# A change to a kernel

A Trainium2 kernel in raw Bass. Each change is traced through the code before it is run; then its result is given, and at the end why.

## The inputs

From the reference program:

~~~python
D_MODEL = 1024
BATCH = 1
SEQ = 1024
DEPTH = 2
GRID_W = 64
CTX_LEN = 256
NORM_EPS = 1e-6
ROPE_BASE = 10000.0
Q_BLOCK = 128
MLA_HEADS = 6
MLA_Q_RANK = 256
MLA_KV_RANK = 128
MLA_NOPE = 64
MLA_ROPE = 32
MLA_V = 64
MLA_WIDTH = MLA_HEADS * MLA_V
MLA_SCALE = (MLA_NOPE + MLA_ROPE) ** -0.5
SWA_HEADS = 6
SWA_KV_HEADS = 2
SWA_REP = SWA_HEADS // SWA_KV_HEADS
SWA_HEAD_DIM = 64
SWA_WINDOW = 128
SWA_WIDTH = SWA_HEADS * SWA_HEAD_DIM
SWA_SCALE = SWA_HEAD_DIM ** -0.5
CONV_CH = 256
CONV_K = 3
MIX_WIDTH = MLA_WIDTH + SWA_WIDTH + CONV_CH
IN_SPLITS = (MLA_Q_RANK, MLA_KV_RANK, MLA_ROPE, SWA_WIDTH, SWA_KV_HEADS * SWA_HEAD_DIM, SWA_KV_HEADS * SWA_HEAD_DIM, CONV_CH, CONV_CH, CONV_CH)
IN_WIDTH = sum(IN_SPLITS)
N_EXPERTS = 16
EXPERT_FF = 512
EC_CAPACITY_FACTOR = 2
N_MOD = 6
DEPTH_2 = 1
CHUNK = 64
PLE_DIM = 256
ROPE_THETA = 10000.0
GLA_HEADS = 4
GLA_WIDTH = D_MODEL // 2
GLA_DK = GLA_WIDTH // 2 // GLA_HEADS
GLA_DV = GLA_WIDTH // GLA_HEADS
GLA_GATE_RANK = 16
def setup_inputs(seed=0):
    out = dict(first_inputs(seed))
    for name, value in second_inputs(seed + 1).items():
        if name != "x":
            out[name + "_2"] = value
    return out
def setup_inputs(seed=0):
    import zlib
    import numpy as np
    out = dict(_drawn_inputs(seed))
    spreads = {}
    factors = {'norm1_g': 4.116,
     'mla_q_norm_g': 8.0,
     'mla_kv_norm_g': 8.0,
     'swa_sink': 8.0,
     'norm2_g': 4.761,
     'b_a_2': 2.957,
     'lam_q2_2': 8.0,
     'lam_k2_2': 8.0,
     'norm_ple_2': 3.056}
    for name, (base, spread) in spreads.items():
        noise = np.random.default_rng([zlib.crc32(name.encode()), seed]).standard_normal(out[name].shape)
        drawn = base * np.exp(spread * noise) if base else spread * noise
        out[name] = __import__('jax').numpy.asarray(drawn.astype(out[name].dtype))
    for name, factor in factors.items():
        out[name] = (out[name] * factor).astype(out[name].dtype)
    return out
~~~

## The kernel

This version passes the check below. Parts that the changes do not touch are left out, as marked.

~~~python
from contextlib import ExitStack, contextmanager
import math
import numpy as np
import concourse.bass as bass
from concourse import mybir
F32 = mybir.dt.float32
F32R = mybir.dt.float32r
BF16 = mybir.dt.bfloat16
U32 = mybir.dt.uint32
I32 = mybir.dt.int32
ALU = mybir.AluOpType
ACT = mybir.ActivationFunctionType
AX = mybir.AxisListType
P = 128
D = 1024
KD = D // P
NCTX, NLAT = 256, 1024
NT = NCTX + NLAT
TT = NT // P
CT = NCTX // P
# ... lines 21 to 23 left out
CAP_L, CAP_C = 2 * NLAT // NE, 2 * NCTX // NE
# ... lines 25 to 36 left out
ARENA = 50000
SEL0 = ARENA - 160
# ... lines 39 to 44 left out
        self.eng, self.sem, self.n, self.base = eng, sem, 0, 0
# ... lines 46 to 49 left out
class Kernel:
    def __init__(self, nc, ctx, aps, columns):
        self.nc, self.a, self.v = nc, aps, columns
        dram = lambda name, *shape: nc.dram_tensor(name, shape, F32, kind="Internal").ap()
        self.parked = dram("parked", P, KD, NT)
# ... lines 55 to 58 left out
        self.psum = ctx.enter_context(nc.psum_tensor("psum", [P, 8 * 512], F32))
        self.bank = [self.psum[:, 512 * b:512 * (b + 1)] for b in range(8)]
        self.pools = [[ctx.enter_context(nc.semaphore(f"stage{k}_{i}")) for i in range(48)] for k in range(2)]
        self.swdge = [[ctx.enter_context(nc.semaphore(f"rows{l}_{i}")) for i in range(11)] for l in range(LAYERS)]
# ... lines 63 to 66 left out
        self.ones = const("ones", [P, P])
# ... lines 68 to 79 left out
    def at(self, off, *shape, dt=F32):
        n = math.prod(shape)
        assert off + n <= ARENA, (off, shape)
        for r0, r1 in ((XT0, HT0), (HT0, PR0), (PR0, ARENA)):
            if dt == F32 and r0 <= off and off + n <= r1:
                start, size = r0, r1 - r0
                break
        else:
            head = off % 8
            start, size = off - head, head + n
        key = (start, size, dt)
        if dt != F32 or key not in self.tensors:
            name = f"words{start}_{len(self.tensors)}"
            self.tensors[key if dt == F32 else name] = t = self.nc.alloc_sbuf_tensor_at(
                name, [P, size], dt, offset=self.arena_at + 4 * start)
        else:
            t = self.tensors[key]
        v = t[:, off - start:off - start + n]
        if len(shape) == 2:
            v = v.rearrange("p (a b) -> p a b", a=shape[0])
        if len(shape) == 3:
            v = v.rearrange("p (a b c) -> p a b c", a=shape[0], b=shape[1])
        return v
    def part(self, off, *shape):
        return self.at(off, *shape, dt=F32R)
    def keep_busy(self, pe, n, bank=7):
        for _ in range(n):
# ... lines 107 to 109 left out
    def stage(self):
        nc = self.nc
        mine, before = self.pools[self.turn % 2], self.pools[(self.turn + 1) % 2]
        left = list(mine)
# ... lines 114 to 125 left out
def linear(k, M, KT, chunks, w_tile, rhs, evac, engines, wide=P, wring=FREE0, before=None, more=None):
    C = len(chunks)
    ring = k.at(wring, 2, KT * wide)
    with k.stage() as (block, sem):
        loaded, full, free = sem(2), sem(2 * C), sem(2 * C)
        own = {"act": sem(), "dve": sem()}
# ... lines 132 to 189 left out
def pick(T, m, t0, n, rows=slice(0, P)):
# ... lines 191 to 197 left out
class Modulation:
    GROUPS, G = 12, 4
    def __init__(self, k, l, sem, ring, rows, banks, columns, groups, slots=4):
# ... lines 201 to 203 left out
        self.loaded, self.made, self.taken, self.turned, self.own = sem(slots), sem(), sem(), sem(), sem()
# ... lines 205 to 209 left out
    def multiply_one(self, pe, x):
        k, j = self.k, x % self.slots
        pe.wait_ge(self.loaded[j], 16 * (x // self.slots) + 16)
        for kt in range(KD):
            part = slice(32 * (kt % 4), 32 * (kt % 4) + 32)
# ... lines 215 to 235 left out
        at = l * 6 * KD
# ... lines 237 to 247 left out
        self.m, self.first, self.n = m, first, len(m.range)
# ... lines 249 to 316 left out
class Norm:
    def __init__(self, k, sem, src, dst, KT, chunks, gain, shift, at_, width=D, each=False, parts=None,
                 parked=None, banks=range(8)):
        self.k, self.src, self.dst, self.gain, self.shift, self.width = k, src, dst, gain, shift, width
        self.parts, self.parked, self.banks = parts, parked, banks
# ... lines 322 to 327 left out
        self.squared, self.summed, self.own, self.biased, self.rooted, self.scaled = [sem() for _ in range(6)]
        self.hi_set, self.even_set, self.odd_set, self.shifted = [sem() for _ in range(4)]
# ... lines 330 to 351 left out
        for c, (t0, n, kts) in enumerate(work):
# ... lines 353 to 358 left out
        for c, (t0, n, kts) in enumerate(self.work if self.parts else []):
# ... lines 360 to 381 left out
        for c, (t0, n, kts) in enumerate(self.work):
# ... lines 383 to 398 left out
    def begin(self, pe):
# ... lines 400 to 404 left out
class Parts:
    def __init__(self, k, sem, src, KT, chunks, parts):
        self.src, self.KT, self.chunks, self.parts = src, KT, chunks, parts
        self.hi_set, self.even_set, self.odd_set = sem(), sem(), sem()
    def rest(self, eng, c, kt):
        t0, n = self.chunks[c]
# ... lines 411 to 416 left out
        for c, (t0, n) in enumerate(self.chunks):
# ... lines 418 to 420 left out
        for c, (t0, n) in enumerate(self.chunks):
# ... lines 422 to 425 left out
        for c, (t0, n) in enumerate(self.chunks):
            for kt in range(0, self.KT, 2):
                self.rest(dve, c, kt)
    def begin(self, pe):
        pass
def norm(k, src, dst, KT, chunks, gain, shift, at_=FREE0, width=D, each=False):
# ... lines 432 to 438 left out
    def __init__(self, k, sem, src, chunks, gain, parts, ring, r, banks, first=None, width=D, slots=8, place=lambda c, kt: KD * c + kt + 1):
# ... lines 440 to 442 left out
        self.first = first
        self.sums_of, self.linked = 2 if first else 1, None
        self.hi_set, self.lo_set, self.squared, self.paired, self.summed, self.meaned, self.rooted, self.r_set, self.own = [sem() for _ in range(9)]
    def his(self, act, c, kts):
        t0, n = self.chunks[c]
# ... lines 448 to 450 left out
        t0, n = self.chunks[c]
# ... lines 452 to 456 left out
        t0, n = self.chunks[c]
# ... lines 458 to 465 left out
        for c, (t0, n) in enumerate(self.chunks):
# ... lines 467 to 471 left out
        t0, n = self.chunks[c]
# ... lines 473 to 481 left out
        t0, n = self.chunks[c]
        dve.wait_ge(self.summed, KD // 2 * self.sums_of * (c + 1))
        bank = lambda w: self.k.bank[self.banks[self.sums_of * c + w]][:, 0:n]
# ... lines 485 to 497 left out
        t0, n = self.chunks[c]
# ... lines 499 to 503 left out
        t0, n = self.chunks[c]
# ... lines 505 to 603 left out
def split_linear(k, M, KT, chunks, w_tile, x, evac, engines, wring, make=None, before=None, beside=None, whi=None, wide=P):
    C, W = len(chunks), KT * wide
    raw, lo = k.at(wring, 2, W), k.part(wring, 2, W)
    hi = k.part(wring + 2 * W if whi is None else whi, 2, W)
    with k.stage() as (block, sem):
        loaded, full, free = sem(2), sem(2 * C), sem(2 * C)
        w_hi, w_lo, pre = sem(), sem(), sem()
        own = {"act": sem(), "dve": sem()}
# ... lines 612 to 681 left out
CKV, KR, SK, SVT, CQ, SQ, CB, CC, CU = 0, 1, 2, 3, 4, 6, 9, 11, 13
SV0 = FREE0
TAB0 = SV0 + 2 * NT
def prepare(k, l, with_ctx):
    PR = k.at(PR0, 15, NT)
    MIX = k.at(HT0, KD, NT)
    SV = k.at(SV0, NT // P * 2, P)
# ... lines 689 to 695 left out
    with k.stage() as (block, sem):
        ld, swapped, used, tfull, own, z, y = [sem() for _ in range(7)]
# ... lines 698 to 730 left out
        def _(dve):
# ... lines 732 to 746 left out
            for f in range(2):
                dve.wait_ge(z, 2)
                for n, (t0, ln) in enumerate(seq):
# ... lines 750 to 753 left out
                    ins = dve.scalar_tensor_tensor(yy[:, t0:t0 + ln - 1], zz[:, t0 + 1:t0 + ln], taps(2, f),
# ... lines 755 to 757 left out
def window_attention(k, l, with_ctx):
    PR, MIX, SV = k.at(PR0, 15, NT), k.at(HT0, KD, NT), k.at(SV0, NT // P * 2, P)
    sink = k.negsink[:, 6 * l:6 * l + 6]
    prev, nxt, idb = (k.bmask[:, n * P:(n + 1) * P] for n in range(3))
    NB, H, WIDE = NLAT // P, 6, 72
    o = XT0
    keys, klo = k.part(o, 2, NT), k.part(o + 2 * NT, 2, NT)
# ... lines 765 to 771 left out
    pt = k.at(TAB0 + 1280, 2, 5, P)
    mx, nb, es = k.at(o, 64), k.at(o + 64, 64), k.at(o + 128, 2, 8)
    assert o + 144 <= HT0
    blocks = ([(0, c) for c in range(CT)] if with_ctx else []) + [(1, b) for b in range(NB)]
    units = [(kind, b, h) for kind, b in blocks for h in range(H)]
    N = len(units)
# ... lines 778 to 781 left out
    half = lambda g: slice(64 * g, 64 * g + 64)
    sums = lambda n: k.bank[6 + n % 2][:, 0:H * WIDE].rearrange("p (h c) -> p h c", c=WIDE)
    with k.stage() as (block, sem):
        k_hi, k_lo, q_hi, q_lo, s_full, nb_set, p_set, sk_set, own = [sem() for _ in range(9)]
        t_full, pt_a, pt_b, pv_done, args_set, o_out, blank, backed, placed = [sem() for _ in range(9)]
# ... lines 787 to 862 left out
        def _(act):
            def keys_of(n):
                t0, nt = pieces[n]
                for g in range(2):
                    for r in (g, 1 - g):
                        ins = act.activation(keys[half(r), g, t0:t0 + nt], PR[half(g), SK, t0:t0 + nt], ACT.Copy)
                    ins.then_inc(k_hi, 1)
            def queries(n):
# ... lines 871 to 873 left out
                for g in range(2):
                    act.activation(qs[g][half(g), n % 2, :, :], PR[half(g), SQ:SQ + 3, t0:t0 + P], ACT.Copy).then_inc(q_hi, 1)
            def exps(u):
# ... lines 877 to 880 left out
                act.activation(pr[:, u % 2, 0:n], k.psum[:, 1024 * (u % 2):1024 * (u % 2) + n], ACT.Exp,
                               bias=nb[:, u:u + 1], scale=SWA_SCALE).then_inc(p_set, 1)
# ... lines 883 to 891 left out
            for u in range(N):
                if u + 1 < N:
# ... lines 894 to 898 left out
                act.activation(pt[:, u % 2, 0:n, :], k.bank[4][:, 0:n * P].rearrange("p (a b) -> p a b", b=P), ACT.Copy).then_inc(pt_a, 1)
# ... lines 900 to 904 left out
        def _(dve):
            link = Links(dve, own)
            def keys_of(n):
                t0, nt = pieces[n]
                for g in range(2):
                    dve.wait_ge(k_hi, 2 * n + g + 1)
                    dve.tensor_tensor(klo[half(g), g, t0:t0 + nt], PR[half(g), SK, t0:t0 + nt], keys[half(g), g, t0:t0 + nt].bitcast(F32),
                                      ALU.subtract).then_inc(k_lo, 1)
            def queries(n):
                t0 = tokens(*blocks[n])
                for g in range(2):
                    dve.wait_ge(q_hi, 2 * n + g + 1)
                    dve.tensor_tensor(qs[g][half(1 - g), n % 2, :, :], PR[half(g), SQ:SQ + 3, t0:t0 + P],
                                      qs[g][half(g), n % 2, :, :].bitcast(F32), ALU.subtract).then_inc(q_lo, 1)
            def maxima(u):
                h = units[u][2]
                dve.wait_ge(s_full, u + 1)
                n = tiles(u) * P
                link(dve.reduce_max(mx[:, u:u + 1], k.psum[:, 1024 * (u % 2):1024 * (u % 2) + n], AX.X))
                dve.tensor_scalar(nb[:, u:u + 1], mx[:, u:u + 1], -SWA_SCALE, sink[:, h:h + 1], ALU.mult, ALU.min).then_inc(nb_set, 1)
            def arguments(n):
                dve.wait_ge(nb_set, H * (n + 1))
                dve.tensor_tensor(es[:, n % 2, 0:H], nb[:, H * n:H * (n + 1)], sink, ALU.subtract).then_inc(args_set, 1)
            def outputs(n):
                e = es[:, n % 2, 0:H]
                per_head = e.rearrange("p (h a) -> p h a", a=1)
                dve.wait_ge(sk_set, n + 1)
                dve.wait_ge(pv_done, H * (n + 1))
                if n >= 2:
                    dve.wait_ge(backed, n - 1)
                link(dve.tensor_tensor(per_head, sums(n)[:, :, 64:65], per_head, ALU.add))
                link(dve.reciprocal(e, e))
                dve.tensor_tensor(heads[:, n % 2], sums(n)[:, :, 0:64], per_head.to_broadcast([P, H, 64]), ALU.mult).then_inc(o_out, 1)
            def place(n):
                t0 = tokens(*blocks[n])
                dve.wait_ge(backed, n + 1)
                dve.tensor_copy(MIX[:, 3:6, t0:t0 + P], k.bank[6 + n % 2][:, 0:3 * P].rearrange("p (f c) -> p f c", c=P)).then_inc(placed, 1)
# ... lines 942 to 948 left out
            for u in range(N):
                if tiles(u) > 4:
# ... lines 951 to 953 left out
                    dve.tensor_copy(pt[:, u % 2, 4, :], k.bank[5][:, 0:P]).then_inc(pt_b, 1)
                if u + 2 < N:
# ... lines 956 to 958 left out
                if u > H:
                    if u % H == 1:
                        outputs(u // H - 1)
# ... lines 962 to 965 left out
            outputs(N // H - 1)
            place(N // H - 1)
KT0, V0 = PR0 + 6 * NT, PR0 + 12 * NT
MLA_ROW = 96
def latent_projections(k, l, with_ctx):
    PR = k.at(PR0, 15, NT)
    QT, KT, V = k.at(XT0, 6, NT), k.at(KT0, 6, NT), k.at(V0, NT // P * 6, P)
# ... lines 973 to 981 left out
    upto = lambda eng, x: sum(takes(eng, y) for y in range(x + 1))
    with k.stage() as (block, sem):
# ... lines 984 to 1008 left out
        def values(eng, t, bank):
            return copy(eng, V[:, 6 * t:6 * t + 6, 0:64], bank[:, 0:384].rearrange("p (a b) -> p a b", b=64))
        @block.scalar
        def _(act):
            for x, (kind, m, t0, n) in enumerate(items):
                if not takes("act", x):
                    continue
                bank = k.bank[x % 8]
                act.wait_ge(full, x + 1)
                if kind == "k":
                    ins = act.activation(KT[0:64, 2 * m, t0:t0 + n], bank[0:64, 0:n], ACT.Copy)
                elif kind == "q":
                    r = slice(0, 64 if x in rotated else 96)
                    ins = act.activation(QT[r, m, t0:t0 + n], bank[r, 0:n], ACT.Copy)
                    if t0 == latents[0][0]:
                        act.activation(KT[64:96, m, :], PR[64:96, KR, :], ACT.Copy)
                else:
                    ins = values(act, m, bank)
                ins.then_inc(out["act"], 1)
            act.wait_ge(ready, len(rotated))
        @block.vector
        def _(dve):
            for x, (kind, m, t0, n) in enumerate(items):
                if not takes("dve", x):
                    continue
                bank = k.bank[x % 8]
                dve.wait_ge(full, x + 1)
                if kind == "k":
                    dve.tensor_copy(KT[0:64, 2 * m + 1, t0:t0 + n], bank[64:P, 0:n]).then_inc(out["dve"], 1)
                elif kind == "q":
                    y, s = rotated.index(x), slice(t0 - NCTX, t0 - NCTX + n)
                    if y == 0:
                        dve.wait_ge(tab_in, 16)
                    dve.tensor_tensor(QT[64:96, m, t0:t0 + n], bank[64:96, 0:n], table[64:96, s], ALU.mult).then_inc(turned, 1)
                    if y >= 3:
                        dve.wait_ge(ready, y - 2)
                    dve.tensor_tensor(tmp[64:96, y % 3, :], bank[96:P, 0:n], table[96:P, s], ALU.mult).then_inc(out["dve"], 1)
                else:
                    values(dve, m, bank).then_inc(out["dve"], 1)
        @block.gpsimd
        def _(pool):
            pool.memset(V[:, :, 64:P], 1.0).then_inc(ones_set, 1)
            pool.wait_ge(ones_set, 1)
            for y, x in enumerate(rotated):
                kind, m, t0, n = items[x]
                pool.wait_ge(turned, y + 1)
                pool.wait_ge(out["dve"], upto("dve", x))
# ... lines 1056 to 1070 stand in the diff
        units += [(h, NCTX + 512 * g, 512, NT // P) for g in range(2)]
    N = len(units)
    steps = [(u, t) for u in range(N) for t in range(units[u][3])]
    begin = [steps.index((u, 0)) for u in range(N)] + [len(steps)]
    def parts_of(u):
        h, t0, n, keys = units[u]
# ... lines 1077 to 1083 stand in the diff
        return range(u + 1, min(u + 2 if u + 1 < N and units[u + 1][3] > CT else u + 3, N))
    def share(u, t):
        mine = ahead(u)
        if not mine:
            return range(0)
        lo, hi, last = upto[mine[0]], upto[mine[-1] + 1], units[u][3] - 2
        cut = lambda x: lo + min(hi - lo, -(-(hi - lo) * min(x, last) // last))
        return range(cut(t), cut(t + 1))
    ripe = lambda u: max(units[u][3] - 2, 1)
    opening = 2 if with_ctx else 1
# ... lines 1094 to 1100 stand in the diff
            def rough(p):
                u, q, c0, n = pieces[p]
# ... lines 1103 to 1111 stand in the diff
                if u:
                    pe.wait_ge(m_row, u)
                n = units[u][2]
                pe.matmul(k.bank[M_BANK][:, 0:n], k.ones[:, :].bitcast(F32R), flat(spread[:, u % 2, 0:n // P, :]),
                          start=True, stop=True).then_inc(m_full, 1)
            def exact(x):
                u, t = steps[x]
                h, t0, n, keys = units[u]
                if t == 0:
                    pe.wait_ge(m_row, u + 1)
                    pe.wait_ge(lo_set, 2 * h + 2)
                if x >= 2:
                    pe.wait_ge(p_set, x - 1)
                to, key = k.bank[C_BANK[x % 2]][:, 0:n], slice(t * P, (t + 1) * P)
# ... lines 1126 to 1154 stand in the diff
                if h >= 2:
                    act.wait_ge(c_full, begin[first_of[h - 1]])
                first = 0 if with_ctx else NCTX
                act.activation(k_hi[0:96, h % 2, :], KT[0:96, h, :], ACT.Copy).then_inc(hi_set, 1)
                act.activation(q_hi[0:96, h % 2, first:NT], QT[0:96, h, first:NT], ACT.Copy).then_inc(hi_set, 1)
            def shift_row(u):
# ... lines 1161 to 1177 stand in the diff
                if t == ripe(u) and u + 1 < N:
# ... lines 1179 to 1201 stand in the diff
                    if cuts > 1:
                        link(dve.reduce_max(mx[:, u % 3, 0:queries], pm[:, u % 3, 0:queries, 0:cuts], AX.X))
                    m = mx[:, u % 3, 0:queries]
                    link(dve.tensor_scalar(m, m if cuts > 1 else pm[:, u % 3, 0:queries, 0], -1.0, None, ALU.mult))
                    if u >= 2:
                        dve.wait_ge(m_full, u - 1)
                    each = lambda v: v.to_broadcast([P, queries, P])
                    dve.tensor_tensor(spread[:, u % 2, 0:queries, :], each(k.ident.rearrange("p (a c) -> p a c", a=1)),
                                      each(m.rearrange("p (q a) -> p q a", a=1)), ALU.mult).then_inc(m_set, 1)
# ... lines 1211 to 1242 stand in the diff
        sp.dma_start(XT, k.a["x"] if l == 0 else k.parked).then_inc(pre, 16)
    chunks = ALL if with_ctx else LAT
    parts = token_parts(k, PR0, HT0)
    rest = lambda sem: BesideTiles(Modulation(k, 0, sem, PR0 + KD * NT, FREE0 + 6 * D, (6,), 7, range(6, 12), slots=2), 1)
    residual(k, KD, KD, chunks, lambda m: tile_of(k.a["w_o"][l], m), parts, lambda m, t0: mod(k, l, 2, m, t0), parked,
             make=lambda sem: Parts(k, sem, MIX, KD, chunks, parts), beside=rest if l == 0 else None)
def mod(k, l, part, m, t0):
    s = 1 if t0 < NCTX else 0
    col = l * 6 * KD + part * KD + m
    return k.mods[:, col, s:s + 1] if isinstance(col, int) else flat(k.mods[:, sl(col), s:s + 1])
def residual(k, M, KT, chunks, w_tile, rhs, gate, before=None, wring=FREE0, make=None, put=None, beside=None):
    XT = k.at(XT0, KD, NT)
    def evac(eng, m, t0, n, bank, link, free, pre):
        if before and isinstance(m, int) and m == 0:
            eng.wait_ge(pre, 16)
        x = pick(XT, m, t0, n)
        g = gate(m, t0) if gate else None
        if g is None:
            eng.tensor_tensor(put(m, t0, n) if put else x, bank[:, 0:n], x, ALU.add).then_inc(free, 1)
        else:
            eng.scalar_tensor_tensor(x, bank[:, 0:n], g, x, ALU.mult, ALU.add).then_inc(free, 1)
    split_linear(k, M, KT, chunks, w_tile, rhs, evac, ["dve"] * len(chunks), wring, make=make, before=before, beside=beside)
def token_parts(k, hi, lo, stride=NT, t1=0):
    h, l = k.part(hi, KD, stride), k.part(lo, KD, NT)
    return (lambda kt, t0, n: h[:, kt, t0 - t1:t0 - t1 + n]), (lambda kt, t0, n: l[:, kt, t0:t0 + n])
def norm_and_park(k, parts, XT, chunks, gain, shift, at_, banks):
    made = {}
    def make(sem):
        made["parked"] = sem()
        made["norm"] = Norm(k, sem, XT, XT, KD, chunks, gain, shift, at_, parts=parts, parked=made["parked"], banks=banks)
        return made["norm"]
    def park(sp, pre):
        t0 = chunks[0][0]
# ... lines 1276 to 1278 left out
def project_in(k, l, with_ctx):
    X, PR, MIX = k.at(XN0, KD, NT), k.at(PR0, 15, NT), k.at(HT0, KD, NT)
    xhi, xlo = k.part(HT0, KD, NT + 2), k.part(XT0, KD, NT + 2)
    col = lambda t: t if t < NCTX else t + 2
    parts = [lambda kt, t0, n, x=x: x[:, kt, col(t0):col(t0) + n] for x in (xhi, xlo)]
    SV = k.at(SV0, NT // P * 2, P)
    o = SV0 + 2 * NT
    r = k.at(o, NT)
    raw, wlo, whi = k.at(o + NT, 2, D), k.part(o + NT, 2, D), k.part(o + NT + 2 * D, 2, D)
    tmp, zeros, bias = k.at(o + NT + 4 * D, NLAT), k.at(SEL0 - D, D), k.at(o + NT + 4 * D + NLAT, 15, 2)
    assert o + NT + 4 * D + NLAT + 30 <= SEL0 - D
# ... lines 1290 to 1301 left out
    first = 0 if with_ctx else NCTX
    q_parts = [(0, NCTX), (NCTX, 512), (NCTX + 512, 512)] if with_ctx else [(NCTX, 512), (NCTX + 512, 512)]
    at = {m: n for n, m in enumerate(order)}
    KV_SUMS, TURN, Q_SUMS = 3, 5, 6
    last = 3 * ((M - 1) % 2) + 2
    acc = k.moe[l] if with_ctx else k.moe[l][NCTX:NT, :]
    shifts = k.mods[:, l * 6 * KD:l * 6 * KD + KD, :]
    with k.stage() as (block, sem):
        loaded, full, free, w_hi, w_lo = sem(2), sem(6), sem(6), sem(), sem()
        ready, shifted, tables_in, parked = sem(), sem(), sem(), sem()
# ... lines 1312 to 1315 left out
        S = Scaled(k, sem, lambda kt, t0, n: X[:, kt, t0:t0 + n], ALL, gain, parts, PR0, r, (6, 7, 6), slots=16,
                   place=lambda c, kt: 2 * kt + c + 1 if c < 2 else 2 * KD + kt + 1)
        @block.sync
        def _(sp):
            for n in range(M):
# ... lines 1321 to 1323 left out
                if n == 1 and l:
                    sp.dma_start(k.parked, X).then_inc(parked, 16)
                if n == 2:
                    sp.wait_ge(S.lo_set, 3 * KD)
# ... lines 1328 to 1330 left out
                    for to, name in ((table, "kr_table"), (cos, "swa_cos"), (sin, "swa_sin")):
                        sp.dma_start(to, k.a[name]).then_inc(tables_in, 16)
        @block.tensor
        def _(pe):
            k.keep_busy(pe, 22)
            def sums(n):
                if n in (KV_SUMS, KV_SUMS + 1):
                    pe.wait_ge(kv_sq, 1)
                    if n == KV_SUMS:
                        for c in (1, 2):
                            t0, nt = ALL[c]
                            pe.matmul(k.bank[5 + c][:, 0:nt], k.ones[:, :], square[:, t0:t0 + nt], start=True, stop=True).then_inc(kv_sum, 1)
                    else:
                        pe.wait_ge(kv_mean, 2)
                        pe.matmul(k.bank[6][:, 0:NCTX], k.ones[:, :], square[:, 0:NCTX], start=True, stop=True).then_inc(kv_sum, 1)
# ... lines 1346 to 1355 left out
                if n in (Q_SUMS, Q_SUMS + 1):
                    pe.wait_ge(q_sq, 2)
                    for c, (t0, nt) in enumerate(q_parts):
                        if (c < 2) != (n == Q_SUMS):
                            continue
# ... lines 1361 to 1364 left out
                        for f, q in enumerate((square, square2)):
                            mm = pe.matmul(k.bank[6 + c % 2][:, 0:nt], k.ones[:, :], q[:, t0:t0 + nt], start=(f == 0), stop=(f == 1))
                        mm.then_inc(q_sum, 1)
            for n in range(M):
# ... lines 1369 to 1372 left out
                for c, (c0, nc) in enumerate(cols[n]):
# ... lines 1374 to 1376 left out
                    for kt in range(KD):
                        if n == 0 and c == 0:
                            pe.wait_ge(S.lo_set, 2 * kt + 2)
                        if n == 0 and c == 1:
                            pe.wait_ge(S.lo_set, 2 * KD + kt + 1)
                        w, out = slice(kt * P, (kt + 1) * P), k.bank[b][:, 0:nc]
                        pe.matmul(out, whi[:, j, w], xhi[:, kt, c0:c0 + nc], start=(kt == 0), stop=False)
                        pe.matmul(out, whi[:, j, w], xlo[:, kt, c0:c0 + nc], start=False, stop=False)
                        mm = pe.matmul(out, wlo[:, j, w], xhi[:, kt, c0:c0 + nc], start=False, stop=(kt == KD - 1))
# ... lines 1386 to 1391 left out
        def _(pool):
# ... lines 1393 to 1395 left out
            t = acc.shape[0] // P
            pool.dma_start(acc.rearrange("(t p) n -> p t n", p=P),
# ... lines 1398 to 1406 left out
            pool.tensor_tensor(MIX[:, 6, first:NT], PR[:, CU, first:NT], PR[:, CB, first:NT], ALU.mult).then_inc(z, 1)
            pool.wait_ge(zeroed, 16)
        @block.scalar
        def _(act):
            def split(n):
# ... lines 1412 to 1414 left out
                act.activation(whi[:, n % 2, :], raw[:, n % 2, :], ACT.Copy).then_inc(w_hi, 1)
# ... lines 1416 to 1422 left out
            def extra(n):
# ... lines 1424 to 1431 left out
                if n == TURN:
                    for g in range(3):
                        act.wait_ge(turned, g + 1)
                        nt = min(4, NT // P - 4 * g)
                        act.activation(SV[:, 8 * g:8 * g + 2 * nt, 0:64], k.bank[6 + g % 2][:, 0:nt * P].rearrange("p (a b) -> p a b", b=64), ACT.Copy).then_inc(own_sv, 1)
# ... lines 1437 to 1464 left out
        def _(dve):
# ... lines 1466 to 1469 left out
            def take(n):
# ... lines 1471 to 1473 left out
                for c, (c0, nc) in enumerate(cols[n]):
# ... lines 1475 to 1485 left out
                    ins = dve.tensor_tensor(PR[:, m, t0:t0 + nc - skip], bank[:, skip:nc], r[:, t0:t0 + nc - skip], ALU.mult)
# ... lines 1487 to 1496 left out
            def turn(m):
                dve.wait_ge(ready, at[m] + 1)
                x = PR[:, m, NCTX:NT]
                for g in range(4):
                    a, b = slice(32 * g, 32 * g + 32), slice(32 * (g ^ 1), 32 * (g ^ 1) + 32)
                    ins = dve.tensor_tensor(tmp[a, :], PR[b, m, NCTX:NT], sin[b, :], ALU.mult)
# ... lines 1503 to 1505 left out
            def convolve(f):
                dve.wait_ge(z, f + 1)
                zz, yy = PR[:, CC + f, :], PR[:, CU + f, :]
                for t0, nt in ([(0, NCTX)] if with_ctx else []) + [(NCTX, NLAT)]:
# ... lines 1510 to 1512 left out
                    ins = dve.scalar_tensor_tensor(yy[:, t0:t0 + nt - 1], zz[:, t0 + 1:t0 + nt], taps(2, f),
# ... lines 1514 to 1582 left out
    with_ctx = l < LAYERS - 1
# ... lines 1584 to 1592 left out
def route(k, l, with_ctx):
    X, Y = k.at(XT0, KD, NT), k.at(HT0, KD, NT)
# ... lines 1595 to 1616 left out
    ROW = (7, 0, 1)
    with k.stage() as (block, sem):
        ld, flip_in, sq_set, wp_set, shb_set, sh_full, sh_out, summed, part_set, folded = [sem() for _ in range(10)]
        meaned, rooted, r_set, y_set, row_full, row_out, added, fold_set = [sem() for _ in range(8)]
        sent = sem(3)
        sub, ex, aff, afft, top, back, own, late, turned = [sem() for _ in range(9)]
# ... lines 1623 to 1626 left out
        def _(sp):
# ... lines 1628 to 1631 left out
            if not with_ctx:
                for j in range(2):
                    if j:
                        sp.wait_ge(row_full, 2 * n)
                    to, w_gu, w_d = k.at(HT0, 2, 12 * 1024)[:, 1 - j, :], k.swdge[l][7 + j], k.swdge[l][9 + j]
# ... lines 1637 to 1640 left out
        def _(pe):
            k.keep_busy(pe, 6)
            def raw(c):
                which, t0, nt = chunks[c]
                for kt in range(KD):
                    part = slice(32 * (kt % 4), 32 * (kt % 4) + 32)
# ... lines 1647 to 1660 left out
            def squares(c, kt, place):
                t0, nt = chunks[c][1:]
                part = slice(32 * place, 32 * place + 32)
                return pe.matmul(k.bank[c][part, 0:nt], counter, Y[:, kt, t0:t0 + nt], start=False, stop=(kt >= 4), skip_group_check=True)
            def fold_part(c):
                which, t0, nt = chunks[c]
                pe.wait_ge(part_set, c + 1)
                for x in range(nt // P):
                    t = t0 // P + x
                    mm = pe.matmul(k.bank[SUM][:, 32 * t:32 * t + 32], parts[:, c, x * P:(x + 1) * P], fold, start=True, stop=True,
                                   skip_group_check=True)
                return mm
            def affinities():
                pe.wait_ge(aff, 1)
                for t in tiles:
                    rr = ctx_rows if t < CT else half_rows[(t - CT) // 4]
                    c0 = (t if t < CT else (t - CT) % 4) * P
# ... lines 1678 to 1864 left out
def experts(k, l, with_ctx):
    ring = k.at(HT0, 2, 12 * 1024)
    o = HT0 + 24 * 1024
    W = SLOTS if with_ctx else CAP_L
# ... lines 1869 to 1881 left out
    acc = k.moe[l]
# ... lines 1883 to 1898 left out
    with k.stage() as (block, sem):
# ... lines 1900 to 1973 left out
        def _(pe):
            k.keep_busy(pe, 70 if with_ctx else 16)
            def transposes(e, i, j, steady):
# ... lines 1977 to 1979 left out
                for g, (k0, kn) in enumerate(groups):
# ... lines 1981 to 1985 left out
                    for kt in range(k0, k0 + kn):
                        c0 = (kt - k0) * W
# ... lines 1988 to 1990 left out
                for g, (k0, kn) in enumerate(groups if with_ctx else []):
                    for kt in range(k0, k0 + kn):
                        c0 = (kt - k0) * W
# ... lines 1994 to 1997 left out
            def body(i, first, last):
                for j in range(2):
# ... lines 2000 to 2018 left out
                    def down(bank, c0, c1, half):
                        for kt in range(4):
                            w0 = 8192 + kt * D + half * 512
                            if thirds:
                                w, to = slice(kt * D + half * 512, kt * D + half * 512 + 512), k.bank[bank][0:CAP_L, :]
# ... lines 2024 to 2126 left out
def combine(k, l, with_ctx):
    XT = k.at(XT0, KD, NT)
    XM, XN = k.at(XM0, KD, NLAT), k.at(XN0, KD, NT)
    R = 8
# ... lines 2131 to 2133 left out
    with k.stage() as (block, sem):
# ... lines 2135 to 2142 left out
        def _(pe):
            k.keep_busy(pe, 9)
            for i in range(len(tiles)):
                pe.wait_ge(loaded[i % R], 16 * (i // R) + 16)
                for q in range(2):
# ... lines 2148 to 2150 left out
                    for f in range(4):
                        c0 = (4 * q + f) * P
# ... lines 2153 to 2155 left out
        def _(dve):
            for i, t in enumerate(tiles):
                tok = t * P
                for q in range(2):
                    n = 2 * i + q
                    dve.wait_ge(full, n + 1)
                    for f in range(4):
                        m = 4 * q + f
                        to = XN[:, m, tok:tok + P] if with_ctx else XM[:, m, tok - NCTX:tok - NCTX + P]
                        ins = dve.scalar_tensor_tensor(to, k.bank[n % 8][:, f * P:(f + 1) * P], mod(k, l, 5, m, tok), XT[:, m, tok:tok + P],
                                                       ALU.mult, ALU.add)
                    ins.then_inc(free, 1)
def second_half(k, l, gain):
    with_ctx = l < LAYERS - 1
    XT, HT = k.at(XT0, KD, NT), k.at(HT0, KD, NT)
# ... lines 2171 to 2174 left out
NCH = NLAT // GC
LT = NLAT // P
DH, DSCALE = 4, 64 ** -0.5
LAM_INIT = 0.8 - 0.6 * math.exp(0.0)
FFT = 22
GQ, GK, GA, GG, DQ, DK, GV, DV = 0, 2, 4, 5, 9, 13, 17, 21
NPROJ = 25
# ... lines 2182 to 2192 left out
def project2(k):
    X, PR = k.at(XM0, KD, NLAT), k.at(PR0, NPROJ, NLAT)
# ... lines 2195 to 2197 left out
    pos, t1, sn, cs = (PR[:, GG + n, :] for n in range(4))
# ... lines 2199 to 2226 left out
        ins = dve.tensor_tensor(PR[:, order[n], 512 * c:512 * c + 512], bank[:, :], r2[:, 512 * c:512 * c + 512], ALU.mult)
# ... lines 2228 to 2323 left out
def linear_attention(k):
    PR, MIX = k.at(PR0, NPROJ, NLAT), k.at(HT0, KD, NT)
    b = decay_sums(k)
    kd, V, qb = k.at(XT0, 2, NLAT), k.at(XT0 + 2048, LT, 512), k.at(XT0 + 6144, 2, NLAT)
# ... lines 2328 to 2339 left out
        ld, vt, vt_a, kt_full, kt_d, s_ready, af, aset, ofull, oout, dsf, own, zer, grown = [sem() for _ in range(14)]
# ... lines 2341 to 2566 left out
def differential_attention(k):
    PR, MIX = k.at(PR0, NPROJ, NLAT), k.at(HT0, KD, NT)
    V, pr = k.at(XT0, LT, 512), k.at(XT0 + 4096, 3, 2, NLAT)
# ... lines 2570 to 2575 left out
    units = [(h, i) for h in range(DH) for i in range(LT)]
    N = len(units)
# ... lines 2578 to 2587 left out
        ld, vt, vt_a, s_full, nbs, ps, own, w2, tfull, t_a, t_d, of, oo = [sem() for _ in range(13)]
# ... lines 2589 to 2801 left out
def feed_up(k):
    X, H = k.at(XF0, KD, NLAT), k.at(PR0, FFT, NLAT)
    o = PR0 + FFT * NLAT
    U, Y = k.at(o, 2, NLAT + 2), k.at(o + 2 * (NLAT + 2), 2, NLAT)
# ... lines 2806 to 2844 left out
    X = k.at(XT0, KD, NT)
# ... lines 2846 to 2851 left out
    total = k.at(o + 4 * D, NLAT)
# ... lines 2853 to 2856 left out
        p_full, gated, sig, mixed_in, added, squared, gathered, t_full, t_mean, t_root, t_inv, scaled = [sem() for _ in range(12)]
# ... lines 2858 to 2863 left out
        early = k.at(o + 4 * D + NLAT, 8)
# ... lines 2865 to 3020 left out
def feed_down(k, load_residual):
    XT, H = k.at(XT0, KD, NT), k.at(PR0, FFT, NLAT)
# ... lines 3023 to 3091 left out
def second_block(k):
    XT, HT, PR, MIX = k.at(XT0, KD, NT), k.at(HT0, KD, NT), k.at(PR0, NPROJ, NLAT), k.at(HT0, KD, NT)
# ... lines 3094 to 3174 left out
    off, at = {}, 0
# ... lines 3176 to 3235 left out
~~~

## The check

Each version is built for the chip and then run in the instruction-level simulator with its race detector on. The run must end, and the outputs must be finite and agree with the reference within bounds. A version can fail by a data race, a semaphore race, a deadlock, NaN or inf, wrong values, a read of memory that it has not written, or a refusal by the build. The simulator fills memory that was never written with NaN and refuses most reads of bytes that still belong to an earlier tile.

## Change 1, to the kernel above

~~~diff
--- before.py
+++ after.py
@@ -1056,15 +1056,15 @@
                 pool.tensor_tensor(QT[64:96, m, t0:t0 + n], QT[64:96, m, t0:t0 + n], tmp[64:96, y % 3, :], ALU.add).then_inc(ready, 1)
 def latent_attention(k, l, with_ctx):
     QT, KT, V, MIX = k.at(XT0, 6, NT), k.at(KT0, 6, NT), k.at(V0, NT // P * 6, P), k.at(HT0, KD, NT)
-    H, R, LAG, ROW = 6, 4, 2, MLA_ROW
+    H, R, LAG, ROW, BATCH = 6, 7, 1, MLA_ROW, 4
     k_hi, k_lo, q_hi = k.part(PR0, 2, NT), k.part(PR0 + 2 * NT, 2, NT), k.part(PR0 + 4 * NT, 2, NT)
     q_lo = k.part(XT0 + 6 * NT, 2, NT)
     o = V0 + 6 * NT
-    pt, rec = k.at(o, R, 512), k.at(o + R * 512, 512)
-    pm, mx = k.at(o + (R + 1) * 512, 3, 4, 4), k.at(o + (R + 1) * 512 + 48, 3, 4)
-    one = k.at(o + (R + 1) * 512 + 64, NT)
-    spread = k.part(o + (R + 1) * 512 + 64 + NT, 2, 4, P)
-    assert o + (R + 1) * 512 + 64 + NT + 8 * P <= SEL0
+    pt, rec, acc = k.at(o, R, 512), k.at(o + R * 512, 512), k.at(o + (R + 1) * 512, 2, 512)
+    o += (R + 3) * 512
+    pm, mx = k.at(o, 3, 4, 4), k.at(o + 48, 3, 4)
+    spread = k.part(o + 64, 2, 4, P)
+    assert o + 64 + 8 * P <= SEL0
     units = []
     for h in range(H):
         units += [(h, 0, NCTX, CT)] if with_ctx else []
@@ -1077,7 +1077,19 @@
         return [(q, c0, min(512, keys * P - c0)) for q in range(n // P) for c0 in range(0, keys * P, 512)]
     pieces = [(u,) + p for u in range(N) for p in parts_of(u)]
     upto = [sum(len(parts_of(v)) for v in range(u)) for u in range(N + 1)]
-    S_BANK, C_BANK, O_BANK, M_BANK = (0, 1, 2), (3, 4), (5, 6), 7
+    S_BANK, D_BANK, C_BANK, O_BANK, M_BANK = (0, 1), 2, (3, 4), (5, 6), 7
+    batches = [(u, t, min(t + BATCH, units[u][3])) for u in range(N) for t in range(0, units[u][3], BATCH)]
+    batch_of = {begin[u] + t: i for i, (u, t0, t1) in enumerate(batches) for t in range(t0, t1)}
+    issued = {begin[u] + t1 - 1 + LAG: i for i, (u, t0, t1) in enumerate(batches)}
+    sums_in = [sum(units[v][3] - 1 for v in range(u)) for u in range(N + 1)]
+    added = lambda x: sums_in[steps[x][0]] + max(steps[x][1], 1)
+    when = []
+    for u in range(N):
+        when.append(max(begin[u + 1] + 2, when[-1] + 4 if when else 0))
+    whole = {when[u]: u for u in range(N)}
+    lower = {when[u] + 1: u for u in range(N)}
+    out_at = {when[u] + 2 + half: (u, half) for u in range(N) for half in range(2)}
+    END = when[-1] + 4
     def ahead(u):
         if units[u][3] <= CT:
             return range(u + 1, u + 1)
@@ -1094,7 +1106,7 @@
     first_of = [min(u for u in range(N) if units[u][0] == h) for h in range(H)]
     with k.stage() as (block, sem):
         hi_set, lo_act, lo_set, one_set, a_full, a_max, m_set, m_full, m_row = [sem() for _ in range(9)]
-        c_full, p_set, d_done, rec_set, o_out, own = [sem() for _ in range(6)]
+        c_full, p_set, d_done, rec_set, o_out, own, summed, den_full, low_set, joined = [sem() for _ in range(10)]
         @block.tensor
         def _(pe):
             k.keep_busy(pe, 5)
@@ -1103,9 +1115,9 @@
                 h, t0 = units[u][:2]
                 if p == upto[first_of[h]]:
                     pe.wait_ge(hi_set, 2 * h + 2)
-                if p >= 3:
-                    pe.wait_ge(a_max, p - 2)
-                pe.matmul(k.bank[S_BANK[p % 3]][:, 0:n], q_hi[0:96, h % 2, t0 + q * P:t0 + (q + 1) * P], k_hi[0:96, h % 2, c0:c0 + n],
+                if p >= 2:
+                    pe.wait_ge(a_max, p - 1)
+                pe.matmul(k.bank[S_BANK[p % 2]][:, 0:n], q_hi[0:96, h % 2, t0 + q * P:t0 + (q + 1) * P], k_hi[0:96, h % 2, c0:c0 + n],
                           start=True, stop=True).then_inc(a_full, 1)
             def shift_rows(u):
                 pe.wait_ge(m_set, u + 1)
@@ -1126,29 +1138,39 @@
                 pe.matmul(to, k_hi[0:ROW + 1, h % 2, key], q_hi[0:ROW + 1, h % 2, t0:t0 + n], start=True, stop=False)
                 pe.matmul(to, k_hi[0:96, h % 2, key], q_lo[0:96, h % 2, t0:t0 + n], start=False, stop=False)
                 pe.matmul(to, k_lo[0:96, h % 2, key], q_hi[0:96, h % 2, t0:t0 + n], start=False, stop=True).then_inc(c_full, 1)
-            def values(x):
-                u, t = steps[x]
+            def values(i):
+                u, first, end = batches[i]
                 h, t0, n, keys = units[u]
-                if t == 0 and u >= 2:
+                if first == 0 and u >= 2:
                     pe.wait_ge(o_out, 2 * (u - 1))
-                pe.wait_ge(p_set, x + 1)
-                pe.matmul(k.bank[O_BANK[u % 2]][:, 0:n], V[:, 6 * t + h, :], pt[:, x % R, 0:n],
-                          start=(t == 0), stop=(t == keys - 1)).then_inc(d_done, 1)
+                pe.wait_ge(p_set, begin[u] + end)
+                for t in range(first, end):
+                    mm = pe.matmul(k.bank[O_BANK[u % 2]][64 * (t % 2):64 * (t % 2) + 64, 0:n], V[:, 6 * t + h, 0:64],
+                                   pt[:, (begin[u] + t) % R, 0:n], start=(t < 2), stop=(t >= keys - 2), skip_group_check=True)
+                mm.then_inc(d_done, 1)
+            def denominators(u):
+                n = units[u][2]
+                pe.wait_ge(summed, sums_in[u + 1])
+                if u:
+                    pe.wait_ge(rec_set, 2 * u)
+                pe.matmul(k.bank[D_BANK][:, 0:n], k.ones[:, :], acc[:, u % 2, 0:n], start=True, stop=True).then_inc(den_full, 1)
             for p in range(upto[opening]):
                 rough(p)
-            pe.wait_ge(one_set, 1)
+            pe.wait_ge(one_set, 2)
             shift_rows(0)
-            for x in range(len(steps)):
-                u, t = steps[x]
-                exact(x)
-                for p in share(u, t):
-                    rough(p)
-                if t == ripe(u) and u + 1 < N:
-                    shift_rows(u + 1)
-                if x >= LAG:
-                    values(x - LAG)
-            for x in range(len(steps) - LAG, len(steps)):
-                values(x)
+            for x in range(END):
+                if x < len(steps):
+                    u, t = steps[x]
+                    exact(x)
+                if x in whole:
+                    denominators(whole[x])
+                if x < len(steps):
+                    for p in share(u, t):
+                        rough(p)
+                    if t == ripe(u) and u + 1 < N:
+                        shift_rows(u + 1)
+                if x in issued:
+                    values(issued[x])
         @block.scalar
         def _(act):
             def operands(h):
@@ -1161,17 +1183,24 @@
                 h, t0, n, keys = units[u]
                 act.wait_ge(m_full, u + 1)
                 act.activation(q_hi[ROW:ROW + 1, h % 2, t0:t0 + n], k.bank[M_BANK][ROW:ROW + 1, 0:n], ACT.Copy).then_inc(m_row, 1)
+            def lower_half(u):
+                n = units[u][2]
+                act.wait_ge(den_full, u + 1)
+                act.wait_ge(d_done, batch_of[begin[u + 1] - 1] + 1)
+                act.activation(acc[64:P, u % 2, 0:n], k.bank[O_BANK[u % 2]][0:64, 0:n], ACT.Copy).then_inc(low_set, 1)
             operands(0)
-            for b in range(2):
-                act.wait_ge(one_set, 1)
-                ins = act.activation(k_hi[ROW:ROW + 1, b, :], one[ROW:ROW + 1, :], ACT.Copy)
             shift_row(0)
-            for x in range(len(steps)):
+            for x in range(END):
+                if x in lower:
+                    lower_half(lower[x])
+                if x >= len(steps):
+                    continue
                 u, t = steps[x]
                 h, t0, n, keys = units[u]
                 act.wait_ge(c_full, x + 1)
                 if x >= R:
-                    act.wait_ge(d_done, x - R + 1)
+                    act.wait_ge(d_done, batch_of[x - R] + 1)
+                    act.wait_ge(summed, added(x - R))
                 act.activation(pt[:, x % R, 0:n], k.bank[C_BANK[x % 2]][:, 0:n], ACT.Exp, scale=MLA_SCALE).then_inc(p_set, 1)
                 if x == begin[first_of[h]] and h + 1 < H:
                     operands(h + 1)
@@ -1179,23 +1208,26 @@
                     shift_row(u + 1)
         @block.gpsimd
         def _(pool):
-            pool.memset(one[ROW:ROW + 1, :], 1.0).then_inc(one_set, 1)
-            pool.wait_ge(one_set, 1)
-            for h in range(1, H):
-                first = 0 if with_ctx else NCTX
-                pool.wait_ge(hi_set, 2 * h + 2)
-                if h >= 2:
-                    pool.wait_ge(c_full, begin[first_of[h - 1]])
-                pool.tensor_tensor(k_lo[0:96, h % 2, :], KT[0:96, h, :], k_hi[0:96, h % 2, :].bitcast(F32), ALU.subtract).then_inc(lo_set, 1)
-                pool.tensor_tensor(q_lo[0:96, h % 2, first:NT], QT[0:96, h, first:NT], q_hi[0:96, h % 2, first:NT].bitcast(F32),
-                                   ALU.subtract).then_inc(lo_set, 1)
+            for b in range(2):
+                pool.memset(k_hi[ROW:ROW + 1, b, :].bitcast(F32), 1.0).then_inc(one_set, 1)
+            for x, (u, t) in enumerate(steps):
+                if t == 0:
+                    continue
+                n = units[u][2]
+                pool.wait_ge(p_set, x + 1)
+                if t == 1 and u >= 2:
+                    pool.wait_ge(o_out, 2 * (u - 1))
+                if t > 1:
+                    pool.wait_ge(summed, sums_in[u] + t - 1)
+                total = pt[:, (x - 1) % R, 0:n] if t == 1 else acc[:, u % 2, 0:n]
+                pool.tensor_tensor(acc[:, u % 2, 0:n], total, pt[:, x % R, 0:n], ALU.add).then_inc(summed, 1)
         @block.vector
         def _(dve):
             link = Links(dve, own)
             def maximum(p):
                 u, q, c0, n = pieces[p]
                 dve.wait_ge(a_full, p + 1)
-                dve.reduce_max(pm[:, u % 3, q, c0 // 512:c0 // 512 + 1], k.bank[S_BANK[p % 3]][:, 0:n], AX.X).then_inc(a_max, 1)
+                dve.reduce_max(pm[:, u % 3, q, c0 // 512:c0 // 512 + 1], k.bank[S_BANK[p % 2]][:, 0:n], AX.X).then_inc(a_max, 1)
                 if p + 1 == upto[u + 1]:
                     queries, cuts = units[u][2] // P, -(-units[u][3] * P // 512)
                     dve.wait_ge(a_max, p + 1)
@@ -1211,32 +1243,38 @@
             def outputs(u, half):
                 h, t0, n, keys = units[u]
                 c = slice(half * n // 2, (half + 1) * n // 2)
-                bank = k.bank[O_BANK[u % 2]]
-                dve.wait_ge(d_done, begin[u + 1])
-                dve.reciprocal(rec[0:64, c], bank[64:P, c]).then_inc(rec_set, 1)
+                mine = slice(64 * (h % 2), 64 * (h % 2) + 64)
+                to = MIX[mine, h // 2, t0 + c.start:t0 + c.stop]
+                dve.wait_ge(den_full, u + 1)
+                dve.reciprocal(rec[:, c], k.bank[D_BANK][:, c]).then_inc(rec_set, 1)
+                dve.wait_ge(low_set, u + 1)
+                dve.tensor_tensor(to, k.bank[O_BANK[u % 2]][64:P, c], acc[64:P, u % 2, c], ALU.add).then_inc(joined, 1)
+                dve.wait_ge(joined, 2 * u + half + 1)
                 dve.wait_ge(rec_set, 2 * u + half + 1)
-                dve.tensor_tensor(MIX[64 * (h % 2):64 * (h % 2) + 64, h // 2, t0 + c.start:t0 + c.stop], bank[0:64, c], rec[0:64, c],
-                                  ALU.mult).then_inc(o_out, 1)
+                dve.tensor_tensor(to, to, rec[mine, c], ALU.mult).then_inc(o_out, 1)
             first = 0 if with_ctx else NCTX
-            dve.wait_ge(hi_set, 1)
-            dve.tensor_tensor(k_lo[0:96, 0, :], KT[0:96, 0, :], k_hi[0:96, 0, :].bitcast(F32), ALU.subtract).then_inc(lo_set, 1)
-            dve.wait_ge(hi_set, 2)
-            dve.tensor_tensor(q_lo[0:96, 0, first:NT], QT[0:96, 0, first:NT], q_hi[0:96, 0, first:NT].bitcast(F32),
-                              ALU.subtract).then_inc(lo_set, 1)
+            def rests(h, part):
+                dve.wait_ge(hi_set, 2 * h + 1 + part)
+                if h >= 2:
+                    dve.wait_ge(c_full, begin[first_of[h - 1]])
+                if part == 0:
+                    dve.tensor_tensor(k_lo[0:96, h % 2, :], KT[0:96, h, :], k_hi[0:96, h % 2, :].bitcast(F32), ALU.subtract).then_inc(lo_set, 1)
+                else:
+                    dve.tensor_tensor(q_lo[0:96, h % 2, first:NT], QT[0:96, h, first:NT], q_hi[0:96, h % 2, first:NT].bitcast(F32),
+                                      ALU.subtract).then_inc(lo_set, 1)
+            rest_at = {begin[first_of[h - 1]] + 7 + 2 * part: (h, part) for h in range(1, H) for part in range(2)}
+            rests(0, 0)
+            rests(0, 1)
             for p in range(upto[opening]):
                 maximum(p)
-            for u in range(N):
-                left = [0, 1] if u else []
-                mine = [p for t in range(units[u][3]) for p in share(u, t)]
-                early = len(share(u, 0)) + len(share(u, 1))
-                for y, p in enumerate(mine):
-                    if left and y >= early and (y - early) % 2 == 0:
-                        outputs(u - 1, left.pop(0))
-                    maximum(p)
-                for half in left:
-                    outputs(u - 1, half)
-            for half in range(2):
-                outputs(N - 1, half)
+            for x in range(END):
+                if x in out_at:
+                    outputs(*out_at[x])
+                if x in rest_at:
+                    rests(*rest_at[x])
+                if x < len(steps):
+                    for p in share(*steps[x]):
+                        maximum(p)
 def mixed(k, l, with_ctx):
     XT, MIX = k.at(XT0, KD, NT), k.at(HT0, KD, NT)
     def parked(sp, pre):
~~~

### Trace

1. Hunks in the diff's order.
- Buffers: R becomes 7, LAG 1, BATCH 4. `acc` (2 x 512) is new, `one` goes, and `pm`, `mx`, `spread` move.
- Schedule: banks split into `S_BANK` (0, 1) and `D_BANK` 2. Tables `batches`, `batch_of`, `issued`, `sums_in`, `when`, `whole`, `lower`, `out_at`, `END` are added.
- Semaphores: `summed`, `den_full`, `low_set`, `joined` are new.
- TensorE: `rough` has two banks, `values` works by batch into two 64-partition halves, `denominators` is new.
- ScalarE: `lower_half` is new, the ones-row copy goes, and the waits before exp change.
- GpSimd: it memsets `k_hi` row 96 and adds up `pt` into `acc`; the rests leave it.
- VectorE: `outputs` is rebuilt, `rests` covers all heads, and the loop goes by step.

2. Space and overlap. NT = 1280, and V takes 10·6·128 = 7680 = 6·NT words, so `o` begins right after V. pt is 7·512, rec 512, acc 2·512: 10·512 = 5120, which is `(R + 3) * 512`. `pm` is 48 words, `mx` 12, and spread starts at 64 with 2·4·128 = 1024. The end is the old `o` + 6208, against 4928 before, so 1280 words (5 KiB) more. PR0 is left out, so the total cannot be formed; if XT0 is 0 and the three regions are contiguous, PR0 = 20544, `o` = 43584 and the end 49792, under SEL0 = 49840. The assert remains.

3. The tables with context: units have 2, 10, 10 key tiles per head, so begin = 0, 2, 12, 22, 24, 34, 44. Then when = 4, 14, 24, max(26, 28) = 28, 36, 46. Batches of unit 2 are t 0–3, 4–7, 8–9, issued at 16, 20, 22. Unit 3's one batch is issued at 24. Keys are unique because each is begin + t1. Last: the final batch is issued at len(steps), `when[-1]` is at least len(steps)+2, and END is when+4, covering lower at +1 and outputs at +2, +3.

4. Does the slot reuse in pt hold? exp(x) writes pt[x % 7] after `d_done, batch_of[x - R] + 1` and `summed, added(x - R)`. For x = 7: x-R = 0 is batch 0, so d_done >= 1; added(0) = 0 + max(0, 1) = 1, the add at step 1 that reads step 0. For x = 19: step 12 is unit 2's t = 0, sums_in[2] = 1 + 9 = 10, so 11, the add at step 13. Both readers of the old slot are waited for. A batch holding x-7 ends by x-4 and is issued by x-3, so TensorE reaches it without needing exp(x).

5. GpSimd sum. At t = 1 it waits p_set x+1, which covers both pt slots; later adds wait for `sums_in[u] + t - 1`, the previous add. Reuse of acc[u % 2] waits `o_out, 2 * (u - 1)`, both halves of unit u-2. Those outputs follow low_set, which follows den_full, so the TensorE read, the ScalarE write and the VectorE read of that half are all past. All operands are SBUF, legal for GpSimd.

6. Could that wait deadlock? Unit 4, t = 1 is step 25 and needs outputs(2), at VectorE steps 26 and 27. The first exp that needs the sum of step 25 is exp(31), for step 24. TensorE's first batch of unit 4 is issued at 28 and needs o_out 6 from the same outputs. VectorE at 27 needs denominators(2) at TensorE step 24, lower_half(2) at ScalarE step 25, and maxima whose roughs are issued by step 26. No path leads back to step 28. Denominators(3) at 28 needs rec_set 6, again from steps 26 and 27. Without context, units are ten steps apart and slack is wider.

7. Two score banks. `rough(p)` waits a_max p-1, so maximum(p-2) has read bank p % 2. Could VectorE stop inside the spread on `m_full, u - 1` while TensorE stands in a rough? During unit 2, `ahead` gives units 3 and 4; these need shift_rows(1) and shift_rows(2), done at unit 0's and unit 1's ripe steps. At the opening, units 0 and 1 have no such wait. VectorE passes outputs and rests before a step's maxima, and those need only earlier TensorE steps.

8. PSUM accumulation. Even t writes partitions 0–63 of the O bank, odd t 64–127, each with `start=(t < 2)`. The PSUM page limits the clearing to the quadrants written, so the second start spares the first half. With two key tiles each half gets one matmul with start and stop. Both halves are full before a read. M = 64 at start partitions 0 and 64 is a legal column tile, and all have K = 128, so no row tiles differ.

9. Bank conflicts. lower_half waits den_full and `batch_of[begin[u + 1] - 1] + 1`; for unit 2 that is batch_of[21]+1, its last batch. The increment rides on the last matmul, and matmuls complete in order by the TensorE page. VectorE's read of bank[64:P] waits low_set, so it never meets ScalarE there. Unit u+2 waits o_out 2(u+1) before its start. D bank: denominators(u) waits rec_set 2u, both reciprocals of u-1.

10. `outputs`. The sum of bank[64:P] and acc[64:P] goes to MIX; one input is in PSUM, which the rules allow. It must land before the product reads it: `joined, 2u+half+1` and `rec_set, 2u+half+1` close that. rec[mine] and to share start quadrants. rec has all 128 rows because ones is [P, P]. The values are even plus odd products over the full sum of exps, so the quotient is unchanged. Within a unit the next reciprocal on rec is at another column range than the product that reads it.

11. Rests. For h = 2, VectorE steps 22+7 = 29 and 31 wait hi_set 5 and 6 (ScalarE operands(2) after exp 22) and c_full 22, the end of head 0's exact products in the same buffers. Exact for head 2 starts at 44 with lo_set 6; in-order increments 1 to 6 come from VectorE alone. Head 1's land at 7 and 9, before 22.

12. The ones row. GpSimd memsets `k_hi[ROW:ROW + 1, b, :].bitcast(F32)` to 1.0, where ScalarE copied it before. TensorE waits one_set 2 before shift_rows(0), hence before any exact reads row 96; both buffers are counted. operands writes rows 0–95 only, so the row survives for later heads. Would the build object to an F32 view written and then read as F32R? The Trainium skill does not say; 1.0 is exact, and `k.ones[:, :].bitcast(F32R)` shows an F32 tensor read so by a matmul in this kernel. This remains a residual risk, not a finding.

13. Weighing: every new buffer has a producer wait and a reuse wait, each semaphore has one incrementing engine, and no cycle was found. The riskiest new access is ScalarE overwriting acc[64:P] while the denominator matmul reads acc, closed by `act.wait_ge(den_full, u + 1)`. What stays open is the ones row's dtype at the build and the unseen PR0. The forecast is that it passes.

Verdict before the run: it passes the check (chance of passing: 83 in 100).

### Result

The version passed the check. It also gave the right result on a Trainium2 chip.

## Why change 1 passed

A near version deadlocked:

~~~text
DeadlockException: Deadlock detected!
simulate(): machine quiescent with 36 timeline(s) still parked — deadlock:
  core 0 I-4916: parked on SemWait { wait: SyncWait { sync_type: semaphore, id: 112, ant_name: Some("stage0_12"), wait_mode: sem_ge_imm, wait_value: Some(6), wait_reg: None }, receive_overhead_ns: 29 }
  core 0 I-5953: parked on SemWait { wait: SyncWait { sync_type: semaphore, id: 116, ant_name: Some("stage0_16"), wait_mode: sem_ge_imm, wait_value: Some(4), wait_reg: None }, receive_overhead_ns: 4 }
[cut]
~~~

From that version to this one:

~~~diff
--- before.py
+++ after.py
@@ -1084,8 +1084,11 @@
     sums_in = [sum(units[v][3] - 1 for v in range(u)) for u in range(N + 1)]
     added = lambda x: sums_in[steps[x][0]] + max(steps[x][1], 1)
-    whole = {begin[u + 1] + 2: u for u in range(N)}
-    lower = {begin[u + 1] + 3: u for u in range(N)}
-    out_at = {begin[u + 1] + 4 + half: (u, half) for u in range(N) for half in range(2)}
-    END = len(steps) + 6
+    when = []
+    for u in range(N):
+        when.append(max(begin[u + 1] + 2, when[-1] + 4 if when else 0))
+    whole = {when[u]: u for u in range(N)}
+    lower = {when[u] + 1: u for u in range(N)}
+    out_at = {when[u] + 2 + half: (u, half) for u in range(N) for half in range(2)}
+    END = when[-1] + 4
     def ahead(u):
         if units[u][3] <= CT:
~~~

The first tight place is head 1's context unit, unit 3, which has only two key tiles; the context units of later heads repeat its spacing. The near version put `denominators(u)` at `begin[u + 1] + 2`: 24 for unit 2 and 26 for unit 3, with unit 2's outputs at 26 and 27.

At 26, TensorE stands in `pe.wait_ge(rec_set, 2 * u)`, value 6, ahead of that step's `rough`. VectorE issues the sixth reciprocal only at 27, after the maxima of step 26. `share(4, 2)` holds two of unit 5's 12 pieces, so those maxima wait for `rough` matmuls behind the stalled TensorE wait: a cycle.

`when.append(max(begin[u + 1] + 2, when[-1] + 4 if when else 0))` moves unit 3's denominators to 28, after both outputs of unit 2.

The message fits. If `sem()` hands out semaphores in list order (those lines are left out), `stage0_12` is `rec_set`, parked at 6, and `stage0_16` is `den_full`, parked at 4: `lower_half(3)`. The names are therefore likely; the values match by themselves. Each engine takes its own instructions in order, and the code places TensorE's wait before the `rough` work that would lead to its release.

The trace in hindsight. Step 6 decided it, using step 3's 28: it tied denominators(3) to `rec_set` 6 and VectorE step 27 to roughs issued by step 26. Recounted, 4, 14, 24, 28, 36, 46 stands.



The result settles the two doubts of step 13: the build accepts the F32 view of the ones row, and the layout fits the unseen PR0. Step 2's total rested on an assumed PR0, as it said; step 12 rested on no page. Step 13 named the `acc` overwrite as riskiest, while the near version's failure was in unit spacing, which steps 3 and 6 had covered.

To carry over. When a change delays a unit's closing work by a fixed number of steps across in-order engines, run the schedule at the shortest unit, and check that each wait's releasing increment does not stand behind work that the waiting engine issues later.
